# A change to a kernel

A Trainium2 kernel in Tile. Each change is traced through the code before it is run; then its result is given, and at the end why.

## The inputs

From the reference program:

~~~python
D_MODEL = 1024
BATCH = 1
SEQ = 1024
DEPTH = 1
N_MEM = 256
EPS = 1e-6
SSD_D_INNER = D_MODEL
SSD_HEAD_DIM = 64
SSD_HEADS = SSD_D_INNER // SSD_HEAD_DIM
SSD_GROUPS = 4
SSD_HEADS_PER_GROUP = SSD_HEADS // SSD_GROUPS
SSD_STATE = 128
SSD_CONV = 4
SSD_CHUNK = 128
SSD_CONV_DIM = SSD_D_INNER + 2 * SSD_GROUPS * SSD_STATE
DIL_PAIRS = ((128, 1), (512, 4), (2048, 16))
DIL_HEADS_PER_GROUP = 4
DIL_HEAD_DIM = 64
DIL_HEADS = len(DIL_PAIRS) * DIL_HEADS_PER_GROUP
DIL_WIDTH = DIL_HEADS * DIL_HEAD_DIM
DIL_OUT_WIDTH = DIL_HEADS_PER_GROUP * DIL_HEAD_DIM
MEM_HEADS = 4
MEM_HEAD_DIM = 192
MEM_WIDTH = MEM_HEADS * MEM_HEAD_DIM
ROPE_THETA = 500000.0
ROPE_FRACTION = 4
PEER_HEADS = 8
PEER_N_KEYS = 128
PEER_EXPERTS = PEER_N_KEYS * PEER_N_KEYS
PEER_QUERY_DIM = 256
PEER_TOPK = 16
PEER_BLOCK = 64
N_BRANCHES = 3
OFF_Z = 0
OFF_XBC = OFF_Z + SSD_D_INNER
OFF_DT = OFF_XBC + SSD_CONV_DIM
OFF_DQ = OFF_DT + SSD_HEADS
OFF_DK = OFF_DQ + DIL_WIDTH
F32 = jnp.float32
~~~

The reference program's inputs, by name, type and shape:

~~~text
x: float32 [1, 1024, 1024]
mem: float32 [1, 256, 1024]
positions: int32 [1, 1024]
norm_mix_w: float32 [1, 1024]
w_in: float32 [1, 1024, 9232]
ssd_conv_w: float32 [1, 4, 2048]
ssd_conv_b: float32 [1, 2048]
ssd_dt_bias: float32 [1, 16]
ssd_a_log: float32 [1, 16]
ssd_d: float32 [1, 16]
ssd_norm_w: float32 [1, 1024]
dil_q_norm_w: float32 [1, 64]
dil_k_norm_w: float32 [1, 64]
mem_norm_w: float32 [1, 1024]
w_mem_kv: float32 [1, 1024, 1536]
mem_q_norm_w: float32 [1, 192]
mem_k_norm_w: float32 [1, 192]
w_ssd_br: float32 [1, 1024, 1024]
w_dil_br: float32 [1, 256, 1024]
w_mem_br: float32 [1, 768, 1024]
w_out: float32 [1, 1024, 1024]
norm_ffn_w: float32 [1, 1024]
peer_w_query: float32 [1, 1024, 2048]
peer_sub_keys: float32 [1, 8, 2, 128, 128]
peer_down: float32 [1, 16384, 1024]
peer_up: float32 [1, 16384, 1024]
~~~

## The kernel

This version passes the check below. Parts that the changes do not touch are left out, as marked.

~~~python
import math
from contextlib import ExitStack
import numpy as np
import concourse.bass as bass
import concourse.tile as tile
from concourse import mybir
from concourse._compat import with_exitstack
F32 = mybir.dt.float32
F32R = mybir.dt.float32r
I32 = mybir.dt.int32
U32 = mybir.dt.uint32
AF = mybir.ActivationFunctionType
ALU = mybir.AluOpType
AX = mybir.AxisListType
P = 128
D = 1024
S = 1024
HB = 512
NT = 4
NMEM = 256
EPS = 1e-6
OFF_Z = 0
OFF_XBC = 1024
OFF_DT = 3072
OFF_DQ = 3088
OFF_DK = OFF_DQ + 768
OFF_DV = OFF_DK + 768
OFF_MQ = OFF_DV + 768
OFF_GATE = OFF_MQ + 768
TOPK = 16
PAIRS = [(a, min(TOPK, TOPK // (a + 1))) for a in range(TOPK)]
NCAND = sum(n for _, n in PAIRS)
NEG = -1e30
SLAB = 528
C_ID, C_LE, C_GT, C_MCUR, C_MPREV, C_M3C, C_M3P, C_Q2 = 0, 128, 256, 384, 512, 640, 768, 896
C_SEL, C_INV = 1408, 1432
N_CST = 1440
K_ID, K_IOTA, N_KEEP = 0, 128, 256
V_MIX, V_FFN, V_MEM, V_SSD, V_CW, V_CB, V_D = 0, 8, 16, 24, 32, 96, 112
N_VEC = 120
R_DTB, R_ALOG, R_DQ, R_DK, R_MQ, R_MK = 0, 16, 32, 96, 160, 352
N_ROW = 544
def shape_constants():
    c = np.zeros((P, N_CST), np.float32)
    i = np.arange(P)
    row, col = i[:, None], i[None, :]
    c[:, C_ID:C_ID + P] = row == col
    c[:, C_LE:C_LE + P] = row <= col
    c[:, C_GT:C_GT + P] = row > col
    c[:, C_MCUR:C_MCUR + P] = np.where(col <= row, 0.0, NEG)
    c[:, C_MPREV:C_MPREV + P] = np.where(col >= row, 0.0, NEG)
    same = (row % 4) == (col % 4)
    c[:, C_M3C:C_M3C + P] = np.where(same & (col // 4 <= row // 4), 0.0, NEG)
    c[:, C_M3P:C_M3P + P] = np.where(same, 0.0, NEG)
    for r in range(4):
        for p in range(P):
            c[p, C_Q2 + r * P + 4 * (p % 32) + r] = 1.0
    for k in range(6):
        for p in range(P):
            c[p, C_SEL + k * 4 + (k * P + p) // 192] = 1.0
    c[:, C_INV:C_INV + 8] = np.exp(np.float32(-math.log(500000.0) * (2.0 / 16)) * np.arange(8, dtype=np.float32))
    keep = np.zeros((P, N_KEEP), np.float32)
    keep[:, K_ID:K_ID + P] = row == col
    keep[:, K_IOTA:K_IOTA + P] = col
    return c, keep
NA = 2
GATHERED = [t for t in range(8) if t % 4 < (4 - NA if t < 4 else NA)]
DENSE = [t for t in range(8) if t not in GATHERED]
ND = len(DENSE)
HEADS_A = [0, 1], [2, 3]
HEADS_B = [6, 7], [4]
HEADS_C = [], [5]
LAG = 5
SW = 2
AHEAD = 50
KEPT = 14
NSL = 21
URGENT = 299
EVAC = 240
D1, D2, D3, U1, U3, U4, H1, H3, L1, L2, L3, L4, WG = 2.31, 4.4, 4.4, 4.4, 4.4, 1.8, 3.0, 1.98, 9, 3.42, 2.21, 5, 5
DOT_A = 1
SPOOL = 3000
ND_BUFS, NU_BUFS = 4, 3
ND_ROWS, NU_ROWS, PIN = 3, 3, 1
LOW = 0
NWR = 4
NWH = 3
NWORK = 14
GROUP = 4
WT = 16
@with_exitstack
def tile_hybrid_block(ctx: ExitStack, tc: tile.TileContext, keep_d, cst_d, vec_d, row_d, pos_d, xT_d, memT_d, w_in, w_mem_kv,
                      w_ssd_br, w_dil_br, w_mem_br, w_out, w_query, subk_d, down_d, up_d, downT_d, out, taps=None):
    nc = tc.nc
    count = [0]
    blocks = [0]
    turn = [0]
    pe_us = [0.0]
    def pool(name, stack=ctx, space=None, side="left"):
        kw = {"space": space} if space else {}
        if space != bass.MemoryType.DRAM:
            kw.update(side=side, reuse_waits="tile")
        return stack.enter_context(tc.tile_pool(name=name, bufs=1, **kw))
    fixed = pool("fixed")
    gsmall = pool("gsmall")
    upool = pool("upool")
    wpool = pool("wpool")
    small = pool("small")
    rows4 = pool("rows4")
    dram = pool("dram", space=bass.MemoryType.DRAM)
    front_stack = ctx.enter_context(ExitStack())
    early_stack = front_stack.enter_context(ExitStack())
    ffix = pool("ffix", front_stack, side="right")
    fsmall = pool("fsmall", front_stack, side="right")
    slabs = pool("slabs", front_stack, side="right")
    psum = pool("psum", early_stack, space=bass.MemoryType.PSUM)
    psums = {"mm": (psum, 4), "s": (psum, 2), "t": (psum, 2)}
    def new(pl, shape, dt, tag, bufs):
        count[0] += 1
        return pl.tile(shape, dt, tag=tag, name=f"{tag}_{count[0]}", bufs=bufs)
    def slab(dt=F32, width=512):
        return new(slabs, [P, SLAB], dt, "slab", NSL)[:, :width]
    def work(dt=F32, width=512):
        return new(slabs, [P, SLAB], dt, "work", NWORK)[:, :width]
    def uslab(dt=F32, width=512):
        return new(upool, [P, 512], dt, "uslab", 16)[:, :width]
    def tiny(n, dt=F32, tag="tiny", bufs=12):
        return new(small, [P, 64], dt, tag, bufs)[:, :n]
    def tiny2(n, dt=F32, tag="tiny2", bufs=6):
        return new(fsmall if tag in ("tiny2", "dt") else small, [P, 128 if tag == "tiny2" else n], dt, tag, bufs)[:, :n]
    def gtiny(n, dt, tag, bufs):
        return new(gsmall, [P, n], dt, tag, bufs)[:, :n]
    def bank(tag):
        pl, bufs = psums[tag]
        return new(pl, [P, 512], F32, tag, bufs)
    def big_ps():
        return bank("mm")
    def ps(tag=None):
        turn[0] += 1
        return bank(tag if tag and psums[tag][1] else "t" if turn[0] % 2 and psums["t"][1] else "s")
    def cost(ap, rate):
        n = 1
        for x in ap.shape[1:]:
            n *= x
        pe_us[0] += rate * max(n, 64) / 2400.0
    def mm(o, lhsT, rhs, **kw):
        cost(o, 4 if rhs.dtype == F32 else 1)
        return nc.tensor.matmul(o, lhsT, rhs, **kw)
    def tr(o, x, i):
        cost(o, 2)
        nc.tensor.transpose(o, x, i)
    def tap(name, index, ap):
        if taps and name in taps:
            nc.sync.dma_start(taps[name][index], ap)
    keep = fixed.tile([P, N_KEEP], F32, name="keep")
    nc.sync.dma_start(keep, keep_d)
    vec = fixed.tile([P, N_VEC], F32, name="vec")
    nc.sync.dma_start(vec, vec_d)
    ident = keep[:, K_ID:K_ID + P]
    iota = keep[:, K_IOTA:K_IOTA + P]
    cst = ffix.tile([P, N_CST], F32, name="cst")
    nc.sync.dma_start(cst, cst_d)
    row = ffix.tile([P, N_ROW], F32, name="row")
    nc.sync.dma_start(row, row_d.partition_broadcast(P))
    pos_i = ffix.tile([P, 8], I32, name="pos_i")
    nc.sync.dma_start(pos_i, pos_d)
    le = cst[:, C_LE:C_LE + P]
    gt = cst[:, C_GT:C_GT + P]
    ones = ffix.tile([P, P], F32, name="ones")
    nc.gpsimd.memset(ones, 1.0)
    last_w = [None]
    def after_weights():
        return tc.issue_after(last_w[0].ins) if last_w[0] is not None else ExitStack()
    def par(*jobs):
        alive = {i: 0.0 for i in range(len(jobs))}
        got = [None] * len(jobs)
        while alive:
            i = min(alive, key=alive.get)
            try:
                next(jobs[i][0])
                alive[i] += 1.0 / jobs[i][1]
                yield
            except StopIteration as e:
                got[i] = e.value
                del alive[i]
        return got
    def some(gen, n):
        for _ in range(n):
            if next(gen, "end") == "end":
                return
            yield
    def chain(*gens):
        got = []
        for g in gens:
            got.append((yield from g))
        return got
    def rsqrt(src, n, mul, add):
        x = tiny(n)
        nc.vector.tensor_scalar(out=x, in0=src, scalar1=mul, scalar2=add, op0=ALU.mult, op1=ALU.add)
        i = tiny(n, I32)
        nc.vector.tensor_scalar(out=i, in0=x.bitcast(I32), scalar1=1, scalar2=None, op0=ALU.logical_shift_right)
        y = tiny(n)
        nc.vector.tensor_scalar(out=y.bitcast(I32), in0=i, scalar1=-1.0, scalar2=float(0x5F3759DF), op0=ALU.mult, op1=ALU.add)
        t = tiny(n)
        for _ in range(3):
            nc.vector.scalar_tensor_tensor(t, y, -0.5, y, op0=ALU.mult, op1=ALU.mult)
            nc.vector.tensor_tensor(out=t, in0=t, in1=x, op=ALU.mult)
            nc.vector.scalar_tensor_tensor(y, t, 1.5, y, op0=ALU.add, op1=ALU.mult)
        return y
    def split(src, hi, lo, eng=None):
        nc.scalar.copy(hi, src)
        (eng or nc.vector).tensor_tensor(out=lo, in0=src, in1=hi.bitcast(F32), op=ALU.subtract)
    def rms_bcast(chunks, ntile, inv_n, eps, tag=None):
        w = ntile * P
        wide = ps(tag)
        for k, c in enumerate(chunks):
            s = work(width=w)
            nc.scalar.activation(out=s, in_=c, func=AF.Square)
            mm(wide[0:1, 0:w], ones[:, 0:1], s, start=k == 0, stop=k == len(chunks) - 1)
        s = work(width=w)[0:1, :]
        nc.scalar.copy(s, wide[0:1, 0:w])
        ss = ps(tag)
        for i in range(ntile):
            tr(ss[:, i:i + 1], s[:, i * P:(i + 1) * P], ident[0:1, 0:1])
        r = rsqrt(ss[:, 0:ntile], ntile, inv_n, eps)
        b = ps(tag)
        for i in range(ntile):
            mm(b[:, i * P:(i + 1) * P], r[:, i:i + 1].to_broadcast([P, P]), ident, start=True, stop=True)
        return b[:, 0:w]
    def weight_block(w, cols, k0, nk):
        width = sum(n for _, n in cols)
        def block(dt, tag, bufs):
            return new(wpool, [P, 512], dt, tag, bufs)[:, 0:nk * width].rearrange("p (k c) -> p k c", k=nk)
        raw = block(F32, "wraw", NWR)
        at = 0
        for c0, n in cols:
            last_w[0] = nc.sync.dma_start(raw[:, :, at:at + n],
                                          w[k0 * P:(k0 + nk) * P, c0:c0 + n].rearrange("(k p) c -> p k c", p=P))
            at += n
        hi, lo = block(F32R, "whi", NWH), block(F32R, "wlo", NWH)
        with tc.high_priority(offset=URGENT):
            blocks[0] += 1
            split(raw, hi, lo, nc.gpsimd if blocks[0] % SPOOL == 0 else None)
        return hi, lo
    def mm_feat(w, cols, nk, act, evac, before_last=None):
        starts = [c0 + at for c0, n in cols for at in range(0, n, P)]
        wide = 4 if psums["mm"][1] == 4 else 2
        for c0 in range(0, len(starts), wide):
            group = starts[c0:c0 + wide]
            now = []
            for x in group:
                if now and now[-1][0] + now[-1][1] == x:
                    now[-1] = (now[-1][0], now[-1][1] + P)
                else:
                    now.append((x, P))
            step = 4 // len(group)
            acc = [big_ps() for _ in group]
            for k0 in range(0, nk, step):
                hi, lo = weight_block(w, now, k0, step)
                for c in range(len(group)):
                    for k in range(step):
                        ah, al = act[k0 + k]
                        first, last = k0 + k == 0, k0 + k == nk - 1
                        h, l = hi[:, k, c * P:(c + 1) * P], lo[:, k, c * P:(c + 1) * P]
                        mm(acc[c], h, ah, start=first, stop=False)
                        mm(acc[c], h, al, start=False, stop=False)
                        mm(acc[c], l, ah, start=False, stop=last)
                yield
                if before_last and k0 + 2 * step == nk:
                    before_last()
            for c in range(len(group)):
                with tc.high_priority(offset=EVAC):
                    evac(c0 + c, acc[c])
    def mm_tok(w, cols, nk, act, pick, ntile, evac):
        width = sum(n for _, n in cols)
        step = per = 512 // width
        acc = [big_ps()[:, 0:per * width].rearrange("p (i c) -> p i c", i=per) for _ in range(ntile // per)]
        for k0 in range(0, nk, step):
            hi, lo = weight_block(w, cols, k0, step)
            for i in range(ntile):
                for k in range(step):
                    ah, al = pick(act[k0 + k][0], i), pick(act[k0 + k][1], i)
                    first, last = k0 + k == 0, k0 + k == nk - 1
                    o = acc[i // per][:, i % per, :]
                    mm(o, ah, hi[:, k, :], start=first and i % per == 0, stop=False, skip_group_check=True)
                    mm(o, ah, lo[:, k, :], start=False, stop=False, skip_group_check=True)
# ... lines 287 to 291 left out
    def natural(ap, i):
        return ap[:, i * P:(i + 1) * P]
    def by4(ap, i):
        return ap[:, i:HB:4]
    picks = [natural, by4, by4]
    cos16 = ffix.tile([P, 8, 16], F32, name="cos16")
    sin16 = ffix.tile([P, 8, 16], F32, name="sin16")
# ... lines 299 to 315 left out
    PI = 3.1415925
# ... lines 317 to 321 left out
    cw = ffix.tile([P, 80], F32, name="cw")
    nc.vector.tensor_scalar(out=cw, in0=vec[:, V_CW:V_CW + 80], scalar1=0.5, scalar2=None, op0=ALU.mult)
    a_neg = ffix.tile([P, 16], F32, name="a_neg")
    nc.scalar.activation(out=a_neg, in_=row[:, R_ALOG:R_ALOG + 16], func=AF.Exp)
    nc.vector.tensor_scalar(out=a_neg, in0=a_neg, scalar1=-1.0, scalar2=None, op0=ALU.mult)
    mqk = ffix.tile([P, 192], F32, name="mqk")
    nc.vector.tensor_tensor(out=mqk, in0=row[:, R_MQ:R_MQ + 192], in1=row[:, R_MK:R_MK + 192], op=ALU.mult)
    halo = ffix.tile([P, 16, 3], F32, name="halo")
    state = ffix.tile([P, 4, 256], F32, name="state")
# ... lines 331 to 343 left out
    def split_u(xs):
        u = []
        for x in xs:
            hi, lo = uslab(F32R), uslab(F32R)
            split(x, hi, lo)
            u.append((hi, lo))
        return u
    y_park = dram.tile([2, 16, P, HB], F32, name="y_park")
    Y_AT = [0, 8, 10]
    Y_N = [8, 2, 6]
    W_BR = [w_ssd_br, w_dil_br, w_mem_br]
    def park_y(hf, b, k, y):
        nc.sync.dma_start(y_park[hf, Y_AT[b] + k], y)
    def gated(hf, u, q, b, merged):
        gate = [None] * 4
        def take_gate(c, p):
            gate[c] = slab()
            nc.scalar.activation(out=gate[c], in_=p, func=AF.Tanh, scale=0.5)
        def take_branch(c, p):
            if merged[4 * q + c] is None:
                merged[4 * q + c] = gate[c]
                nc.vector.scalar_tensor_tensor(gate[c], gate[c], 1.0, p, op0=ALU.add, op1=ALU.mult)
            else:
                nc.vector.scalar_tensor_tensor(gate[c], gate[c], 1.0, p, op0=ALU.add, op1=ALU.mult)
                m = merged[4 * q + c]
                nc.gpsimd.tensor_tensor(out=m, in0=m, in1=gate[c], op=ALU.add)
        chunks = Splitter(Y_N[b], lambda k: y_park[hf, Y_AT[b] + k])
        yield from mm_feat(w_in, [(OFF_GATE + b * D + q * 512, 512)], 8, u, take_gate, chunks.prepare)
        yield from mm_feat(W_BR[b], [(q * 512, 512)], Y_N[b], chunks, take_branch)
    class Splitter:
        def __init__(self, n, chunk, loads=True):
            self.n, self.chunk, self.loads = n, chunk, loads
            self.raw, self.done = {}, {}
        def fetch(self, k):
            if k < self.n and k not in self.raw:
                self.raw[k] = slab()
                with after_weights():
                    nc.sync.dma_start(self.raw[k], self.chunk(k))
# ... lines 382 to 391 left out
        def __getitem__(self, k):
            self.prepare(k)
            self.prepare(k + 1)
            return self.done[k]
# ... lines 396 to 448 left out
    def ssd_proj(hf, u, g):
        xbc = [None] * 4
        fid = [2 * g, 2 * g + 1, 8 + g, 12 + g]
        def take_xbc(c, pst):
            f = fid[c]
            r = slab(width=515)
            nc.gpsimd.tensor_copy(r[:, 0:3], halo[:, f, :])
            nc.scalar.copy(r[:, 3:515], pst)
            if hf == 0:
                nc.gpsimd.tensor_copy(halo[:, f, :], r[:, 512:515])
            acc = slab()
            nc.scalar.activation(out=acc, in_=r[:, 0:512], func=AF.Identity, scale=cw[:, 4 * f:4 * f + 1], bias=cw[:, 64 + f:65 + f])
            for j in (1, 2, 3):
                nc.vector.scalar_tensor_tensor(acc, r[:, j:j + 512], cw[:, 4 * f + j:4 * f + j + 1], acc,
                                               op0=ALU.mult, op1=ALU.add)
            t = r[:, 0:512]
            nc.scalar.activation(out=t, in_=acc, func=AF.Tanh)
            xbc[c] = acc
            nc.vector.scalar_tensor_tensor(acc, t, 1.0, acc, op0=ALU.add, op1=ALU.mult)
            tap("xbc", (slice(f * P, (f + 1) * P), slice(hf * HB, hf * HB + HB)), acc)
        yield from mm_feat(w_in, [(OFF_XBC + 256 * g, 256), (OFF_XBC + 1024 + 128 * g, 128), (OFF_XBC + 1536 + 128 * g, 128)], 8, u, take_xbc)
        sz = [None] * 2
        def take_z(c, pst):
            sz[c] = slab()
            nc.scalar.activation(out=sz[c], in_=pst, func=AF.Tanh, scale=0.5)
            nc.vector.scalar_tensor_tensor(sz[c], sz[c], 1.0, pst, op0=ALU.add, op1=ALU.mult)
        yield from mm_feat(w_in, [(OFF_Z + 256 * g, 256)], 8, u, take_z)
        return xbc, sz
    def ssd_scan(hf, g, dts, proj):
        (dt, da, dec), (xbc, sz) = dts, proj
        tag = "st"[g % 2]
        y = [work(), work()]
        bT, cT = xbc[2], xbc[3]
        for c in range(NT):
# ... lines 483 to 496 left out
            G = work()
# ... lines 498 to 502 left out
            L = work()
            nc.scalar.activation(out=L, in_=sg, func=AF.Exp)
            nc.vector.tensor_tensor(out=btok[:, 128:256], in0=tp[:, 384:512], in1=le, op=ALU.mult)
            L3 = L.rearrange("p (h s) -> p h s", h=4)
            nc.vector.tensor_tensor(out=L3, in0=L3, in1=btok[:, 128:256].unsqueeze(1).to_broadcast([P, 4, P]), op=ALU.mult)
            yp = ps(tag)
            mm(yp[:, 256:512], cT[:, cols], state[:, g, :], start=True, stop=True, skip_group_check=True)
            for h in range(4):
                mm(yp[:, h * 64:(h + 1) * 64], L3[:, h, :], xd[:, h * 64:(h + 1) * 64], start=True, stop=True, skip_group_check=True)
            yt = G[:, 0:256]
            nc.vector.tensor_tensor(out=yt.rearrange("p (h d) -> p h d", h=4), in0=yp[:, 256:512].rearrange("p (h d) -> p h d", h=4),
# ... lines 514 to 535 left out
    kv_park = dram.tile([3, P, 4, 512], F32, name="kv_park")
    def dil_project(hf, u, g):
        qk = [None] * NT
        ss = tiny(32)
        def take_qk(i, pst):
            qk[i] = slab()
            nc.scalar.copy(qk[i], pst[:, 0, :])
            sq = slab()
            nc.scalar.activation(out=sq, in_=pst[:, 0, :], func=AF.Square)
            nc.vector.tensor_reduce(out=ss[:, i * 8:(i + 1) * 8], in_=sq.rearrange("p (h d) -> p h d", d=64), axis=AX.X, op=ALU.add)
        yield from mm_tok(w_in, [(OFF_DQ + 256 * g, 256), (OFF_DK + 256 * g, 256)], 8, u, natural, NT, take_qk)
        r = rsqrt(ss, 32, 1.0 / 64, EPS)
        for i in range(NT):
            q3 = qk[i].rearrange("p (h d) -> p h d", d=64)
            nc.vector.tensor_tensor(out=q3, in0=q3, in1=r[:, i * 8:(i + 1) * 8].unsqueeze(2).to_broadcast([P, 8, 64]), op=ALU.mult)
            for j, rr in ((0, R_DQ), (1, R_DK)):
                nc.vector.tensor_tensor(out=q3[:, 4 * j:4 * j + 4, :], in0=q3[:, 4 * j:4 * j + 4, :],
                                        in1=row[:, rr:rr + 64].unsqueeze(1).to_broadcast([P, 4, 64]), op=ALU.mult)
            a = tiny2(128).rearrange("p (h d) -> p h d", d=16)
            b = tiny2(128).rearrange("p (h d) -> p h d", d=16)
            tt = hf * NT + i
            nc.vector.tensor_tensor(out=b[:, :, 0:8], in0=q3[:, :, 8:16], in1=sin16[:, tt, 0:8].unsqueeze(1).to_broadcast([P, 8, 8]), op=ALU.mult)
            nc.vector.tensor_tensor(out=b[:, :, 8:16], in0=q3[:, :, 0:8], in1=sin16[:, tt, 8:16].unsqueeze(1).to_broadcast([P, 8, 8]), op=ALU.mult)
            nc.vector.tensor_tensor(out=a, in0=q3[:, :, 0:16], in1=cos16[:, tt, :].unsqueeze(1).to_broadcast([P, 8, 16]), op=ALU.mult)
            nc.vector.tensor_tensor(out=q3[:, :, 0:16], in0=a, in1=b, op=ALU.add)
        vs = [slab(), slab()]
        def take_v(n, pst):
            nc.scalar.copy(vs[n], pst)
        yield from mm_tok(w_in, [(OFF_DV + 256 * g, 256)], 8, u, picks[g], NT, take_v)
        qkT = []
        for ch in range(4):
            tp = ps()
            for i in range(NT):
                tr(tp[:, i * P:(i + 1) * P], qk[i][:, ch * P:(ch + 1) * P], ident)
            dst = slab()
            nc.scalar.copy(dst, tp)
            qkT.append(dst)
            yield
        for i in range(NT):
            kv[hf, g, i] = ([picks[g](k, i) for k in qkT[2:4]], vs[i // 2][:, (i % 2) * 256:(i % 2) * 256 + 256])
        if hf == 0:
            if g:
                for n, t in enumerate(qkT[2:4] + vs):
                    nc.sync.dma_start(kv_park[g, :, n, :], t)
            else:
                for n in range(2):
                    nc.sync.dma_start(kv_park[0, :, 0, n * P:(n + 1) * P], kv[0, 0, NT - 1][0][n])
                nc.sync.dma_start(kv_park[0, :, 0, 256:512], kv[0, 0, NT - 1][1])
        return qkT[0:2]
    def kv_load(g):
# ... lines 586 to 593 left out
        else:
            for i in range(NT):
                kv[0, g, i] = ([picks[g](k, i) for k in ts[0:2]], ts[2 + i // 2][:, (i % 2) * 256:(i % 2) * 256 + 256])
    def unit(hf, g, i, qT, st):
        blocks = [kv[hf, g, i]]
        if g == 0:
# ... lines 600 to 610 left out
        for hp in range(2):
# ... lines 612 to 616 left out
            for hh in range(2):
                h = 2 * hh + hp
                nc.vector.tensor_tensor_reduce(out=pr[hp][:, hh * 256:hh * 256 + nk], in0=sp[:, hh * 256:hh * 256 + nk], in1=mask,
                                               scale=1.0, scalar=NEG, op0=ALU.add, op1=ALU.max, accum_out=st[:, 256 + h:257 + h])
        nc.vector.tensor_scalar(out=nm, in0=st[:, 256:260], scalar1=-0.125, scalar2=None, op0=ALU.mult)
        pT = []
        for hp in range(2):
            for hh in range(2):
                h = 2 * hh + hp
                x = pr[hp][:, hh * 256:hh * 256 + nk]
                nc.scalar.activation(out=x, in_=x, func=AF.Exp, scale=0.125, bias=nm[:, h:h + 1], accum_out=st[:, 260 + h:261 + h])
            tp = ps()
            for hh in range(2):
# ... lines 630 to 636 left out
        for h in range(4):
            for n, (_, v) in enumerate(blocks):
                at = ((h // 2) * nb + n) * P
                mm(op[:, h * 64:(h + 1) * 64], pT[h % 2][:, at:at + P], v[:, h * 64:(h + 1) * 64], start=n == 0, stop=n == nb - 1)
        nc.scalar.copy(st[:, 0:256], op[:, 0:256])
    def join(a, b):
        m, e = tiny(4), tiny(8)
# ... lines 644 to 655 left out
    def states():
        two = [work(width=528), work(width=528)]
        return [two[i // 2][:, (i % 2) * 264:(i % 2) * 264 + 264] for i in range(NT)]
    def dil_units(hf, g, qT, other):
        if hf:
            kv_load(g)
        st = states()
        for i in range(NT):
            unit(hf, g, i, qT, st[i])
            if other:
                join(other[i], st[i])
            yield
        return other or st
    def dil_order(st1):
        nat = states()
        for n in range(NT):
            pp = ps()
            for r in range(4):
                mm(pp[:, 0:264], cst[32 * n:32 * n + 32, C_Q2 + r * P:C_Q2 + (r + 1) * P], st1[r][32 * n:32 * n + 32, :],
                   start=r == 0, stop=r == 3, tile_position=(32 * n, 0))
            nc.scalar.copy(nat[n], pp[:, 0:264])
        return nat
    def dil_close(hf, qT, nat):
        if hf:
            kv_load(0)
        y = [work(), work()]
        for n in range(NT):
            a = work(width=264)
            unit(hf, 0, n, qT, a)
            join(a, nat[n])
            m = tiny(4)
            nc.vector.reciprocal(m, a[:, 260:264])
            a3 = a[:, 0:256].rearrange("p (h d) -> p h d", d=64)
            nc.vector.tensor_tensor(out=a3, in0=a3, in1=m.unsqueeze(2).to_broadcast([P, 4, 64]), op=ALU.mult)
            tap("ydil", (slice(hf * HB + n * P, hf * HB + (n + 1) * P),), a[:, 0:256])
            tp = ps()
            for ch in range(2):
                tr(tp[:, ch * P:(ch + 1) * P], a[:, ch * P:(ch + 1) * P], ident)
            for ch in range(2):
                nc.scalar.copy(y[ch][:, n * P:(n + 1) * P], tp[:, ch * P:(ch + 1) * P])
            yield
        for ch in range(2):
            park_y(hf, 1, ch, y[ch])
    mem_park = dram.tile([2, 3, P, 512], F32, name="mem_park")
# ... lines 700 to 709 left out
            def take_v(i, pst):
                nc.scalar.copy(s[1][:, 256:512] if i == 0 else s[2][:, 0:256], pst[:, 0, 0:256])
                nc.scalar.copy(s[2][:, 256 + i * P:256 + (i + 1) * P], pst[:, 0, 256:384])
            def take_k(i, pst):
                nc.scalar.copy(mk[i][:, 0:384], pst[:, 0, :])
# ... lines 715 to 734 left out
    PIECES = [[(0, 0, 128, 0), (1, 0, 64, 128)], [(2, 0, 128, 256), (1, 64, 64, 192)]]
    def mem_proj(hf, u, j):
        s = []
        for n in range(3):
            t = slab()
            with after_weights():
                nc.sync.dma_start(t, mem_park[j, n])
            s.append(t)
        kT = [s[0][:, 0:256], s[0][:, 256:512], s[1][:, 0:256]]
        mv = [(s[1][:, 256:512], s[2][:, 256:384]), (s[2][:, 0:256], s[2][:, 384:512])]
        qm = [None] * 3
        wide = ps()
        def take(c, pst):
            qm[c] = slab()
            nc.scalar.copy(qm[c], pst)
            sq = slab()
            nc.scalar.activation(out=sq, in_=qm[c], func=AF.Square)
            at = C_SEL + 4 * (3 * j + c) + 2 * j
            mm(wide[0:2, :], cst[:, at:at + 2], sq, start=c == 0, stop=c == 2)
        yield from mm_feat(w_in, [(OFF_MQ + 384 * j, 384)], 8, u, take)
        sT = work()[0:2, :]
        nc.scalar.copy(sT, wide[0:2, :])
        ss = ps()
        for i in range(NT):
            tr(ss[:, i * 2:(i + 1) * 2], natural(sT, i), ident[0:2, 0:2])
        rs = rsqrt(ss[:, 0:8], 8, 1.0, 192 * EPS)
        return qm, rs, kT, mv
    def mem_units(hf, j, proj):
        qm, rs, kT, mv = proj
        y = [work() for _ in range(3)]
        for i0 in (0, 2):
            pr = [work(), work()]
            mx, l = tiny(4), tiny(4)
            for hd in range(2):
                sp = ps()
                for i in range(2):
                    for n, (ch, r0, nr, _) in enumerate(PIECES[hd]):
                        mm(sp[:, i * 256:(i + 1) * 256], qm[ch][r0:r0 + nr, (i0 + i) * P:(i0 + i + 1) * P], kT[ch][r0:r0 + nr, :],
                           start=n == 0, stop=n == 1)
                m2 = mx[:, 2 * hd:2 * hd + 2]
                nc.vector.tensor_reduce(out=m2, in_=sp.rearrange("p (i m) -> p i m", i=2), axis=AX.X, op=ALU.max)
                r2 = rs[:, 2 * i0 + hd:2 * i0 + 4:2]
                nc.vector.scalar_tensor_tensor(m2, m2, -1.0, r2, op0=ALU.mult, op1=ALU.mult)
                for i in range(2):
                    nc.scalar.activation(out=pr[hd][:, i * 256:(i + 1) * 256], in_=sp[:, i * 256:(i + 1) * 256], func=AF.Exp,
                                         scale=r2[:, i:i + 1], bias=m2[:, i:i + 1], accum_out=l[:, 2 * hd + i:2 * hd + i + 1])
            yield
            nc.vector.reciprocal(l, l)
            diag = work()
            nc.vector.tensor_tensor(out=diag.rearrange("p (h t) -> p h t", h=4), in0=ident.unsqueeze(1).to_broadcast([P, 4, P]),
                                    in1=l.unsqueeze(2).to_broadcast([P, 4, P]), op=ALU.mult)
            pT = []
            for hd in range(2):
                tp = ps()
                for i in range(2):
                    for mb in range(2):
                        at = (2 * mb + i) * P
                        mm(tp[:, at:at + P], pr[hd][:, (2 * i + mb) * P:(2 * i + mb + 1) * P], diag[:, (2 * hd + i) * P:(2 * hd + i + 1) * P],
                           start=True, stop=True)
                t = work()
                nc.scalar.copy(t, tp)
                pT.append(t)
            yield
            op = [ps(), ps()]
            for hd in range(2):
                for ch, r0, nr, f0 in PIECES[hd]:
                    for mb in range(2):
                        v = mv[mb][f0 // 256]
                        mm(op[ch // 2][r0:r0 + nr, (ch % 2) * 256:(ch % 2) * 256 + 256], v[:, f0 % 256:f0 % 256 + nr],
                           pT[hd][:, mb * 256:(mb + 1) * 256], start=mb == 0, stop=mb == 1, skip_group_check=True)
            for ch in range(3):
                nc.scalar.copy(y[ch][:, i0 * P:(i0 + 2) * P], op[ch // 2][:, (ch % 2) * 256:(ch % 2) * 256 + 256])
            yield
        for ch in range(3):
            tap("ymem", (slice((3 * j + ch) * P, (3 * j + ch + 1) * P), slice(hf * HB, hf * HB + HB)), y[ch])
            park_y(hf, 2, 3 * j + ch, y[ch])
    h_park = dram.tile([S, D], F32, name="h_park")
    hn_park = dram.tile([S, D], F32, name="hn_park")
    hnT_park = dram.tile([8, P, NA * P], F32, name="hnT_park")
    def close(hf, merged):
        t0 = hf * HB
        h = [None] * 8
        for q in range(2):
            def take(c, pst):
                k = 4 * q + c
                h[k] = slab()
                with after_weights():
                    nc.sync.dma_start(h[k], xT_d[k * P:(k + 1) * P, t0:t0 + HB])
                nc.vector.scalar_tensor_tensor(h[k], pst, 0.5, h[k], op0=ALU.mult, op1=ALU.add)
                tap("h", (slice(k * P, (k + 1) * P), slice(t0, t0 + HB)), h[k])
            yield from mm_feat(w_out, [(q * 512, 512)], 8, Splitter(8, lambda k: merged[k], False), take)
        def park(chunks, dst, tiles):
            for i in tiles:
                for q in range(2):
                    tp = ps()
                    for c in range(4):
                        tr(tp[:, c * P:(c + 1) * P], chunks[4 * q + c][:, i * P:(i + 1) * P], ident)
                    s = work()
                    nc.scalar.copy(s, tp)
                    nc.sync.dma_start(dst[t0 + i * P:t0 + (i + 1) * P, q * 512:(q + 1) * 512], s)
                yield
        b = rms_bcast(h, NT, 1.0 / D, EPS)
        hn = []
        hs = []
        for k in range(8):
            s = slab()
            nc.vector.scalar_tensor_tensor(s, h[k], vec[:, V_FFN + k:V_FFN + k + 1], b, op0=ALU.mult, op1=ALU.mult)
            hi, lo = uslab(F32R), uslab(F32R)
            split(s, hi, lo)
            hn.append((hi, lo))
            hs.append(s)
        if hf == 0:
            for k in range(8):
                nc.sync.dma_start(hnT_park[k], hs[k][:, (4 - NA) * P:])
        yield from park(hs, hn_park, [i for i in range(NT) if hf * NT + i in GATHERED])
        yield from park(h, h_park, range(NT))
        return hn
    def top16(x, v, ix):
        nc.vector.max(out=v[:, 0:8], in_=x)
        nc.vector.max_index(out=ix[:, 0:8], in_max=v[:, 0:8], in_values=x)
        nc.vector.match_replace(out=x, in_to_replace=v[:, 0:8], in_values=x, imm_value=-3e38)
        nc.vector.max(out=v[:, 8:16], in_=x)
        nc.vector.max_index(out=ix[:, 8:16], in_max=v[:, 8:16], in_values=x)
# ... lines 858 to 895 left out
    sc_park = dram.tile([8, 4, P, 512], F32, name="sc_park")
    scored = set()
    def route(hf, hn, aside):
        def project(qd):
            qT = [None] * 4
            def take(c, pst):
                qT[c] = slab()
                nc.scalar.copy(qT[c], pst)
            sk = slab()
            with after_weights():
                nc.sync.dma_start(sk, subk_d[:, qd * 512:(qd + 1) * 512])
            yield from mm_feat(w_query, [(qd * 512, 512)], 8, hn, take)
            return qT, sk
        def scores(qd, got):
            qT, sk = got
            for i in range(NT):
                sp = ps()
# ... lines 913 to 918 left out
                yield
        got = yield from project(0)
        for qd in range(4):
            if qd == 1:
                aside()
            if qd < 3:
                _, got = yield from par((scores(qd, got), NT), (project(qd + 1), 8))
            else:
                yield from scores(qd, got)
    def heads(first, later):
        found = {}
# ... lines 930 to 957 left out
    def slots_for_gather(expert, gate):
        ids = gtiny(2 * P, I32, "ids", 3)
        nc.vector.tensor_copy(ids[:, 0:128], expert)
        tp = ps()
        tr(tp[:, 0:128], expert, ident)
        nc.vector.tensor_copy(ids[:, 128:256], tp[:, 0:128])
        return ids, gate
    zpad = [rows4.tile([P, 4, 4, 32], F32, name=f"zpad{i}") for i in range(2)]
    for z in zpad:
        nc.gpsimd.memset(z, 0.0)
    def row4(tag, bufs):
        return new(rows4, [P, D], F32, tag, bufs)
    def pinned(ins):
        if PIN:
            tc.keep_in_program_order(ins)
    def dots(tt, ids, gate):
# ... lines 974 to 977 left out
        def dot(j, r):
            parts = DOT_A if tt < NT else 1
            w = D // parts
            for n in range(parts):
                c = slice(n * w, (n + 1) * w)
                x = nc.vector.tensor_tensor_reduce(out=r[:, c], in0=r[:, c], in1=hn[:, c], scale=1.0, scalar=act[:, j:j + 1] if n else 0.0,
                                                   op0=ALU.mult, op1=ALU.add, accum_out=act[:, j:j + 1])
                if n == 0:
                    pinned(x)
# ... lines 987 to 997 left out
        coef = gtiny(P, F32, "coef", 2)
# ... lines 999 to 1007 left out
        if len(dots_left) == len(GATHERED) - 1:
            paces["dots"] = D2
        if not dots_left:
            paces["ups"] = U4
    def ups(tt, ids, cT):
        tok = slice(tt * P, (tt + 1) * P)
        c3 = cT.rearrange("p (q j) -> p q j", q=4)
        up = new(up_pool[0], [P, D], F32, "up", 1)
        rows = []
        def diagonal(q, s):
            at = 32 * q + 4 * s
            return zpad[s % 2].rearrange("p j q c -> p (j q c)")[:, at:at + 3 * 129 + 1:129]
        def add(s, jj, q, r):
            if jj == 0 and q == 0:
                for p in range(4):
                    nc.gpsimd.memset(diagonal(p, (s - 2) % 8), 0.0)
                for p in range(4):
                    nc.vector.tensor_copy(diagonal(p, s), c3[:, p, 4 * s:4 * s + 4])
            for hh in range(2):
                x = nc.tensor.matmul(up[32 * q:32 * q + 32, hh * 512:(hh + 1) * 512], zpad[s % 2][:, jj, q, :], r[:, hh * 512:(hh + 1) * 512],
                                     start=s == 0 and jj == 0, stop=s == 7 and jj == 3, tile_position=(0, 32 * q), skip_group_check=True)
                if hh == 0:
                    pinned(x)
            pe_us[0] += 0.41
        for s in range(8):
            for jj in range(4):
                for q in range(4):
                    t = 32 * q + 4 * s + jj
                    extra = not dots_left and t % 2
                    r = row4("rowd", ND_BUFS) if extra else row4("rowu", NU_BUFS)
                    nc.gpsimd.indirect_dma_start(out=r, out_offset=None, in_=up_d,
                                                 in_offset=bass.IndirectOffsetOnAxis(ap=ids[:, 128 + t:129 + t], axis=0))
                    rows.append((s, jj, q, r))
                    if len(rows) == (NU_ROWS if dots_left else 2 * NU_ROWS):
                        add(*rows.pop(0))
                    yield
        for x in rows:
            add(*x)
        h = row4("rowu", NU_BUFS)
        nc.sync.dma_start(h, h_park[tok, :])
        nc.vector.tensor_tensor(out=h, in0=h, in1=up, op=ALU.add)
        nc.sync.dma_start(out[tok, :], h)
    NB = ND * P // WT
    w_park = dram.tile([NB, P, P, WT], F32, name="w_park")
    def gates_of(d, expert, gate, alloc, ps, hot, stage_of):
        t, slots = alloc(), alloc()
        ei = gtiny(P, I32, "ei", 1)
        nc.vector.tensor_copy(ei, expert)
        nc.vector.tensor_scalar(out=ei, in0=ei, scalar1=7, scalar2=None, op0=ALU.logical_shift_right)
        nc.vector.tensor_copy(t[:, 0:128], ei)
        nc.vector.scalar_tensor_tensor(t[:, 128:256], t[:, 0:128], -128.0, expert, op0=ALU.mult, op1=ALU.add)
        tp = ps()
        for n, x in enumerate((t[:, 0:128], t[:, 128:256], gate)):
            tr(tp[:, n * P:(n + 1) * P], x, ident)
        nc.scalar.copy(slots[:, 0:384], tp[:, 0:384])
        nc.scalar.activation(out=t[:, 0:384], in_=tp[:, 0:384], func=AF.Copy, scale=-1.0)
        yield
        sl = slots[:, 0:384].rearrange("p (n t) -> p n t", n=3)
        iota4 = iota.unsqueeze(1).to_broadcast([P, 4, P])
        todo = []
        def product():
            (o2, og), stage, b, t4 = todo.pop(0)
            pw = ps()
            for tq in range(4):
                pinned(mm(pw[:, tq * P:(tq + 1) * P], o2[:, tq, :], og[:, tq, :], start=True, stop=True))
            for c0, n, part in stage:
                nc.scalar.copy(part[:, :, t4 * 4:t4 * 4 + 4], pw.rearrange("p (t c) -> p c t", t=4)[:, c0:c0 + n, :])
            if t4 == WT // 4 - 1:
                for c0, n, part in stage:
                    nc.sync.dma_start(w_park[d * (P // WT) + b, :, c0:c0 + n, :], part)
        for b in range(P // WT):
            stage = stage_of(b)
            for t4 in range(WT // 4):
                t0 = b * WT + t4 * 4
                def of(n):
                    return sl[:, n, t0:t0 + 4].unsqueeze(2).to_broadcast([P, 4, P])
                o2, og = (hot(n).rearrange("p (t c) -> p t c", t=4) for n in range(2))
                nc.vector.tensor_tensor(out=o2, in0=iota4, in1=of(1), op=ALU.is_equal)
                if d >= NA:
                    nc.vector.tensor_tensor(out=og, in0=iota4, in1=of(0), op=ALU.is_equal)
                    for tq in range(4):
                        nc.scalar.activation(out=og[:, tq, :], in_=og[:, tq, :], func=AF.Copy, scale=sl[:, 2, t0 + tq:t0 + tq + 1])
                for tq in range(4) if d < NA else ():
                    x = t0 + tq
                    nc.scalar.activation(out=og[:, tq, :], in_=iota, func=AF.Abs, bias=t[:, x:x + 1])
                    nc.scalar.activation(out=og[:, tq, :], in_=og[:, tq, :], func=AF.Relu, scale=t[:, 256 + x:257 + x], bias=slots[:, 256 + x:257 + x])
                todo.append(((o2, og), stage, b, t4))
                if len(todo) == 2:
                    product()
                yield
        product()
    def dense(hn, dpool):
        NW = ND * P
        def dslab(dt=F32):
            return new(dpool, [P, NW], dt, "coef", 16)
        acc = []
        for n, tt in enumerate(DENSE):
            a = new(dpool, [P, D], F32, f"acc{n}", 1)
            with after_weights():
                nc.sync.dma_start(a, h_park[tt * P:(tt + 1) * P, :])
            acc.append(a)
        for k in range(8):
            x = dslab()[:, 0:NA * P]
            with after_weights():
                nc.sync.dma_start(x, hnT_park[k])
            split(x, hn[k][0][:, 0:NA * P], hn[k][1][:, 0:NA * P])
        def hidden(c, behind=False):
            p = ps()[:, 0:NW]
            for k0 in (0, 4):
                raw = new(wpool, [P, 512], F32, "wraw", NWR)
                last_w[0] = nc.sync.dma_start(raw.rearrange("p (k e) -> p k e", k=4), downT_d[c][:, k0:k0 + 4, :])
                hi, lo = new(wpool, [P, 512], F32R, "whi", NWH), new(wpool, [P, 512], F32R, "wlo", NWH)
                split(raw, hi, lo)
                for k in range(4):
                    ah, al = hn[k0 + k]
                    h, l = natural(hi, k), natural(lo, k)
                    x = mm(p, h, ah, start=k0 + k == 0, stop=False)
                    if behind and k0 + k == 0:
                        pinned(x)
                    mm(p, h, al, start=False, stop=False)
                    mm(p, l, ah, start=False, stop=k0 + k == 7)
            g = dslab() if LAG < c < KEPT else new(dpool, [P, NW], F32, "g", LAG + 1)
            nc.scalar.activation(out=g, in_=p, func=AF.Gelu)
            if KEPT <= c < AHEAD:
                nc.sync.dma_start(g_park[c], g)
            return g
        def parked(c):
            g = new(dpool, [P, NW], F32, "g", LAG + 1)
            nc.sync.dma_start(g, g_park[c])
            return g
        ahead = {}
        g_park = dram.tile([P, P, NW], F32, name="g_park")
        def begin():
            for c in range(LAG + 1, AHEAD):
                g = hidden(c)
                if c < KEPT:
                    ahead[c] = g
                yield
        def gates():
            stages = new(dpool, [P, 2, P, WT], F32, "wbig", 2)
            hots = new(dpool, [P, 8, NW], F32, "wbig", 2)
            step = [0]
            def hot(n):
                step[0] += n == 0
                return hots[:, 2 * (step[0] % 4) + n, :]
            for d, tt in enumerate(DENSE):
                if tt >= NT:
                    while tt not in routed:
                        next(sides[-1][0])
                        yield
                    yield from gates_of(d, *routed[tt], dslab, big_ps, hot, lambda b: [(0, P, stages[:, b % 2])])
        paces.update(dots=D3, ups=U3, heads=H3, later=L3)
        yield from par((gates(), 66), (begin(), AHEAD - LAG - 1))
        for c in range(LAG + 1):
            ahead[c] = hidden(c, True)
            yield
        wbig = [None]
        paces.update(later=L4)
        sides.append([heads(*HEADS_C), pe_us[0]])
        def product(c):
            g = ahead.pop(c)
            if c % 8 == 0:
                wbig[0] = new(dpool, [P, NB, 8, WT], F32, "wbig", 2)
                last_w[0] = nc.sync.dma_start(wbig[0], w_park[:, :, c:c + 8, :].rearrange("b p c t -> p b c t"))
            g3 = g.rearrange("p (b t) -> p b t", t=WT)
            nc.vector.tensor_tensor(out=g3, in0=g3, in1=wbig[0][:, :, c % 8, :], op=ALU.mult)
            hi, lo = dslab(F32R), dslab(F32R)
            split(g, hi, lo)
            return hi, lo
        for c0 in range(0, P, GROUP):
            coef = [None] * GROUP
            for dh in range(2):
                o = [big_ps() for _ in range(ND)]
                for j in range(GROUP):
                    c = c0 + j
                    if dh == 0:
                        if KEPT <= c + LAG < P:
                            ahead[c + LAG] = (parked if c + LAG < AHEAD else hidden)(c + LAG)
                        coef[j] = product(c)
                    raw = new(wpool, [P, 512], F32, "wraw", NWR)
                    last_w[0] = nc.sync.dma_start(raw, up_d[c * P:(c + 1) * P, dh * 512:(dh + 1) * 512])
                    hi = new(wpool, [P, 512], F32R, "whi", NWH)
                    lo = new(wpool, [P, 512], F32R, "wlo", NWH)
                    split(raw, hi, lo)
                    ch, cl = coef[j]
                    for n in range(ND):
                        mm(o[n], natural(ch, n), hi, start=j == 0, stop=False)
                        mm(o[n], natural(ch, n), lo, start=False, stop=False)
                        mm(o[n], natural(cl, n), hi, start=False, stop=j == GROUP - 1)
                    yield
                for n in range(ND):
                    a = acc[n][:, dh * 512:(dh + 1) * 512]
                    nc.vector.tensor_tensor(out=a, in0=a, in1=o[n], op=ALU.add)
        for n, tt in enumerate(DENSE):
            nc.sync.dma_start(out[tt * P:(tt + 1) * P, :], acc[n])
    def ssd(hf, u, last):
        dts, proj = yield from chain(ssd_dt(hf, u), ssd_proj(hf, u, 0))
        for g in range(4):
            beside = (ssd_proj(hf, u, g + 1), 12) if g < 3 else last
            _, proj = yield from par((ssd_scan(hf, g, dts, proj), 4), beside)
        return proj
    def attend(hf, u, mp):
        _, mp = yield from par((mem_units(hf, 0, mp), 6), (mem_proj(hf, u, 1), 8))
        _, q1 = yield from par((mem_units(hf, 1, mp), 6), (dil_project(hf, u, 1), 16))
        st, q2 = yield from par((dil_units(hf, 1, q1, None), 4), (dil_project(hf, u, 2), 16))
        _, q0 = yield from par((dil_units(hf, 2, q2, st), 4), (dil_project(hf, u, 0), 16))
        return q0, dil_order(st)
    def sums_begin():
        early_stack.close()
        later = pool("later_ps", front_stack, space=bass.MemoryType.PSUM)
        psums.update(mm=(later, 4), s=(later, 2), t=(later, 0))
        up_pool.append(pool("up_pool", space=bass.MemoryType.PSUM, side="right"))
    def front(hf, u, before):
        merged = [None] * 8
        mp = (yield from ssd(hf, u, (chain(*before, mem_proj(hf, u, 0)), 8 + 34 * len(before))))[-1]
        if hf and SW == 1:
            sums_begin()
        q0, nat = yield from attend(hf, u, mp)
        if hf and SW == 2:
            sums_begin()
        yield from par((dil_close(hf, q0, nat), 4), (gated(hf, u, 0, 0, merged), 16))
        if hf:
            if SW == 3:
                sums_begin()
            early.append(PE_(early_gates()))
            paces.update(later=L2)
            sides.append([early[0], pe_us[0]])
        for q, b in ((0, 2), (0, 1), (1, 0), (1, 2), (1, 1)):
            yield from gated(hf, u, q, b, merged)
        kv.clear()
        return merged
    queue, ready, routed = [], [], {}
    dots_left = list(GATHERED)
    paces = {}
    IDLE = 1.0
    sides = []
    def early_gates():
        def stage_of(b):
            return [(32 * k, 32, work().rearrange("p (c t) -> p c t", t=WT)) for k in range(4)]
        for d, tt in enumerate(DENSE):
            if tt < NT:
                while tt not in routed:
                    yield IDLE
                for _ in gates_of(d, *routed[tt], work, ps, lambda n: work(), stage_of):
                    yield paces["gates"]
    def behind(steps):
        while True:
            prev = next((i for i in reversed(nc.cur_bb.bb.instructions) if i.engine == mybir.EngineType.DVE), None)
            with tc.issue_after(prev):
                step = next(steps, None)
            if step is None:
                return
            yield step
    def gathers(todo, job, pace):
        while True:
            if todo and (job is dots or up_pool):
                for _ in job(*todo.pop(0)):
                    yield paces[pace]
            else:
                yield IDLE
    no = lambda x: x
    PA, PB, PE_ = no, no, no
    def main():
        u = split_u(norm_u(xT_d, 0, HB, V_MIX))
        merged = yield from front(0, u, [mem_prepare()])
        del u
        hn = yield from close(0, merged)
        xs = []
        paces.update(dots=D1, ups=U1, heads=H1, later=L1, gates=WG)
        sides.append([PA(heads(*HEADS_A)), pe_us[0]])
        yield from route(0, hn, lambda: xs.extend(norm_u(xT_d, HB, HB, V_MIX)))
        del hn
        sides.append([gathers(queue, dots, "dots"), pe_us[0]])
        sides.append([gathers(ready, ups, "ups"), pe_us[0]])
        u = split_u(xs)
        merged = yield from front(1, u, [])
        del u, xs
        hn = yield from close(1, merged)
        while len(routed) < NA:
            next(sides[0][0])
        for _ in early[0]:
            pass
        sides.append([PB(heads(*HEADS_B)), pe_us[0]])
        yield from route(1, hn, lambda: None)
        front_stack.close()
        last = pool("last_ps", space=bass.MemoryType.PSUM)
        psums.update(mm=(last, 4), s=(last, 2))
        yield from dense(hn, pool("dpool", side="right"))
    up_pool, early = [], []
    for _ in main():
        for side in list(sides):
            while side[1] <= pe_us[0]:
                with tc.high_priority(offset=-LOW):
                    step = next(side[0], None)
                if step is None:
                    sides.remove(side)
                    break
                side[1] += step
    busy = True
    while busy:
        busy = any([next(side[0], IDLE) != IDLE for side in sides]) or queue or ready
def _layout(inp):
    def f(a):
        return np.ascontiguousarray(a)
    def per(v, n):
        return np.asarray(v).reshape(n, P).T
    cst, keep = shape_constants()
    vec = np.concatenate(
        [per(inp["norm_mix_w"][0], 8), per(inp["norm_ffn_w"][0], 8), per(inp["mem_norm_w"][0], 8), per(inp["ssd_norm_w"][0], 8),
         np.asarray(inp["ssd_conv_w"][0]).reshape(4, 16, P).transpose(2, 1, 0).reshape(P, 64), per(inp["ssd_conv_b"][0], 16),
         per(np.repeat(np.asarray(inp["ssd_d"][0]), 64), 8)], axis=1)
    rows = np.concatenate([np.asarray(inp[n][0]) for n in
                           ("ssd_dt_bias", "ssd_a_log", "dil_q_norm_w", "dil_k_norm_w", "mem_q_norm_w", "mem_k_norm_w")])
    down = np.asarray(inp["peer_down"][0])
    return {
        "keep": keep, "cst": cst, "vec": f(vec), "rows": f(rows), "pos": f(np.asarray(inp["positions"])[0].reshape(8, P).T),
        "xT": f(np.asarray(inp["x"])[0].T), "memT": f(np.asarray(inp["mem"])[0].T), "w_in": f(inp["w_in"][0]),
        "w_mem_kv": f(inp["w_mem_kv"][0]), "w_ssd_br": f(inp["w_ssd_br"][0]), "w_dil_br": f(inp["w_dil_br"][0]),
        "w_mem_br": f(inp["w_mem_br"][0]), "w_out": f(inp["w_out"][0]), "w_query": f(inp["peer_w_query"][0]),
        "subk": f(np.asarray(inp["peer_sub_keys"])[0].reshape(16, P, P).transpose(2, 0, 1).reshape(P, 16 * P)),
        "down": f(down), "up": f(inp["peer_up"][0]),
        "downT": f(down.reshape(P, P, 8, P).transpose(0, 3, 2, 1)),
    }
def kernel(**inputs):
    import concourse.bacc as _bacc
    from concourse.bass_utils import run_bass_kernel_spmd as _run
    nc = _bacc.Bacc("TRN2", target_bir_lowering=False, num_devices=1)
    arrays, args = {}, []
    for name, a in _layout(inputs).items():
        arrays[f"in_{name}_dram"] = a
        args.append(nc.dram_tensor(f"in_{name}_dram", a.shape, mybir.dt.from_np(a.dtype), kind="ExternalInput").ap())
    args.append(nc.dram_tensor("out_0_dram", (S, D), F32, kind="ExternalOutput").ap())
    with tile.TileContext(nc) as tc:
        tile_hybrid_block(tc, *args)
    r = _run(nc, [arrays], core_ids=[0])
    return r.results[0]["out_0_dram"].reshape(1, S, D)
~~~

## The check

Each version is built for the chip and then run in the instruction-level simulator with its race detector on. The run must end, and the outputs must be finite and agree with the reference within bounds. A version can fail by a data race, a semaphore race, a deadlock, NaN or inf, wrong values, a read of memory that it has not written, or a refusal by the build. The simulator fills memory that was never written with NaN and refuses most reads of bytes that still belong to an earlier tile. Tile gives a tile its slot at its first write; tiles of one tag take their slots in the order in which the code first writes them, while other ready work may be reordered; a deadlock over slots is found when the kernel is built. The race detector takes semaphore waits and drains, with what follows from them, as order. Queue order serves between TensorE's matmuls and transposes, except in the row-tile case below; on another engine it does not order a compute instruction's write after an earlier compute instruction's read, whatever the distance. It also counts as data races, when nothing orders them, two engines on one PSUM bank and 32-partition quadrant, reads included; two matmuls from different row tiles of one tiling mode into one bank and quadrant; and two Pool instructions in which different Q7 cores both read or both write the same 16 partitions, the cores being counted from each operand's start partition. A wait on an engine's compute instruction covers its earlier compute instructions. Most reads of SBUF or PSUM bytes last written under another tensor's name are refused, padding included.

## Change 1, to the kernel above

~~~diff
--- before.py
+++ after.py
@@ -72,12 +72,12 @@
 HEADS_C = [], [5]
 LAG = 5
 SW = 2
-AHEAD = 50
-KEPT = 14
+AHEAD = 24
+KEPT = 16
 NSL = 21
 URGENT = 299
 EVAC = 240
-D1, D2, D3, U1, U3, U4, H1, H3, L1, L2, L3, L4, WG = 2.31, 4.4, 4.4, 4.4, 4.4, 1.8, 3.0, 1.98, 9, 3.42, 2.21, 5, 5
+D1, D2, D3, U1, U3, U4, H1, H3, L1, L2, L3, L4, WG = 2.31, 4.4, 4.4, 4.4, 4.4, 1.26, 3.0, 3.88, 9, 3.58, 2.52, 5, 5
 DOT_A = 1
 SPOOL = 3000
 ND_BUFS, NU_BUFS = 4, 3
~~~

### Trace

1. The diff, hunk by hunk.
   - `AHEAD` 50 → 24: range of `begin()`, its `par` weight, the split between `parked` and `hidden`, rows of `g_park` used.
   - `KEPT` 14 → 16: which hidden tiles take tag "coef" (16 slots, `dslab`) instead of "g" (`LAG + 1` = 6 slots), and which rows are parked.
   - `U4` 1.8 → 1.26, `H3` 1.98 → 3.88, `L3` 3.42 → 3.58, `L4` 2.21 → 2.52: side-job pace only. No shape changes.

2. Coverage of `ahead`. `LAG` = 5, so `begin()` runs c = 6..23. Tiles c = 6..15 go into `ahead`; c = 16..23 are stored by `nc.sync.dma_start(g_park[c], g)`. The next loop fills c = 0..5. In the product loop the fetch condition is `KEPT <= c + LAG < P`: at c = 11 it calls `parked(16)`, at c = 18 `parked(23)`, at c = 19 `hidden(24)`, at c = 122 `hidden(127)`. Every `ahead.pop(c)` for 0..127 has one producer, and every row of `g_park` read is written earlier under that same name. Indices close.

3. Tag "g", 6 slots. In `begin()` only c = 16..23 take it, each released after its store. Then c = 0..5 fill all six. From c = 11 on, one is fetched per popped tile; at that point 0..5 have been consumed, so at most six are live (16..21 when c = 16 is about to be popped). No overrun there.

4. The paces. `side[1] += step` changes only how often a side generator advances. In `gates()`, `while tt not in routed: next(sides[-1][0])` drives the heads forward itself when `H3` makes them late. With `HEADS_B = [6, 7], [4]`, tiles 6 and 7 are the ones needed. This closes for the printed part; the body of `heads` is partly left out.

5. Tag "coef" before the products. Is there room in 16 slots? The eight `x = dslab()` loads of `hnT_park` are each released after their `split`. `g = dslab() if LAG < c < KEPT` now takes c = 6..15, ten tiles, against c = 6..13, eight, before. `gates_of` takes `t, slots = alloc(), alloc()`: DENSE is [2, 3, 6, 7], and `gates()` serves 6 and 7, so two tiles each, four if they overlap. 10 + 4 = 14 ≤ 16. This phase fits, and the gate tiles are released after their last readers.

6. Tag "coef" in the first group, c0 = 0, GROUP = 4. At `dh == 0`, `coef[j] = product(c)` runs for c = 0..3, each with `hi, lo = dslab(F32R), dslab(F32R)`. The popped tiles 0..3 are of tag "g" and return no "coef" slot. Held on entry: 10 (c = 6..15).
   - j = 0: 12 held.
   - j = 1: 14.
   - j = 2: 16, full.
   - j = 3: `hi` needs a 17th slot, `lo` an 18th.
   
   With the old value the count was 8 + 8 = 16, an exact fit.

7. Can any of the 16 be released in time? Two families hold them.
   - Kept tiles 6..15: the first last-reader is `product(6)`, whose `split(g, hi, lo)` writes its own "coef" tiles. Those come later in code order than `product(3)`'s, and tiles of one tag are first written in code order. So tile 6 cannot be released before `product(3)` has slots.
   - `coef[0..2]`: they are read again at `dh == 1`, in `natural(ch, n)` and `natural(cl, n)`. So each stays until those matmuls.

8. Could the `dh == 1` matmuls for j = 0 be moved ahead of `product(3)`, freeing two slots? They write `o = [big_ps() for _ in range(ND)]`, four tiles of tag "mm". `psums.update(mm=(last, 4), ...)` gives exactly four banks, all held by the `dh == 0` accumulators. Each of those closes at `stop=j == GROUP - 1`, the matmul with `coef[3]`, and is then added to `acc`. So the second half's banks wait on `coef[3]`, and `coef[3]` waits on a slot that only the second half can free. The cycle closes: `product(3)` hi → slot of `coef[0]` → `dh == 1` matmul → "mm" bank → `dh == 0`, j = 3 matmul → `product(3)` hi.

9. Do reordering or timing avoid it? The ten kept tiles are all written in `begin()`, and their slots precede the products' in tag order. The demand is 18 for 16 slots whatever the paces, so no schedule escapes.

10. Weighing. Indices, `g_park`, tag "g" and the paces hold. The certain fault is the "coef" tag in the first dense product group, two slots short with a cycle through the "mm" banks. Being a slot cycle, it is to be found when the kernel is built, before any value is computed. The forecast is a deadlock.

Verdict before the run: it deadlocks (chance of passing: 3 in 100).

### Result

The version deadlocked.

~~~text
DeadlockException: Deadlock detected!
Tile coef_4880_23451 (needed by I-23453, InstTensorCopy from kernel.py::211) is waiting for a slot of tag 'coef' of pool 'dpool' (bufs=16); all of that tag's slots are held by coef_4408_20516, coef_4425_20595, coef_4440_20693, coef_4455_20772, coef_4472_20870, coef_4489_20969, coef_4507_21052, coef_4522_21151, coef_4545_21250, coef_4560_21376, coef_4855_23343, coef_4856_23344, coef_4868_23389, coef_4869_23390, coef_4874_23423, coef_4875_23424.
Tile g_5043_24253 (needed by I-24254, InstDMACopy from kernel.py::1136) is waiting for a slot of tag 'g' of pool 'dpool' (bufs=6); all of that tag's slots are held by g_4825_23204, g_4836_23260, g_4847_23323, g_4991_23989, g_5026_24178, g_5035_24217.
Tile rowu_4898_23538 (needed by I-23541, InstDMACopy from kernel.py::1038) is waiting for a slot of tag 'rowu' of pool 'rows4' (bufs=3); all of that tag's slots are held by rowu_4861_23370, rowu_4873_23411, rowu_4885_23473.
Tile mm_4886_23488 (needed by I-23498, InstMatmult from kernel.py::148) is waiting for a slot of tag 'mm' of pool 'last_ps' (bufs=4); all of that tag's slots are held by mm_4850_23336, mm_4851_23337, mm_4852_23338, mm_4853_23339.
Tile whi_4900_23551 (needed by I-23553, InstTensorCopy from kernel.py::211) is waiting for a slot of tag 'whi' of pool 'wpool' (bufs=3); all of that tag's slots are held by whi_4883_23457, whi_4891_23494, whi_4895_23517.
Tile wraw_4930_23700 (needed by I-23701, InstDMACopy from kernel.py::1188) is waiting for a slot of tag 'wraw' of pool 'wpool' (bufs=4); all of that tag's slots are held by wraw_4899_23549, wraw_4903_23573, wraw_4915_23628, wraw_4924_23671.
Tile rowd_4918_23646 (needed by I-23649, InstDMACopy from kernel.py::990) is waiting for a slot of tag 'rowd' of pool 'rows4' (bufs=4); all of that tag's slots are held by rowd_4803_23100, rowd_4893_23510, rowd_4897_23533, rowd_4906_23591.
[cut]
~~~

## Trying a fix

Step 6 found it: `coef_4880_23451`, needed by a copy, is the `hi` of `product(3)`; ten holders, `coef_4408_20516` to `coef_4560_21376`, are kept tiles, six are `coef[0..2]`. `KEPT = 16` set it off. Restoring 14 leaves eight kept tiles and needs no SBUF. The message is cut.

~~~diff
--- before.py
+++ after.py
@@ -74,5 +74,5 @@
 SW = 2
 AHEAD = 24
-KEPT = 16
+KEPT = 14
 NSL = 21
 URGENT = 299
~~~

Eight kept tiles, c = 6..13, plus four `hi`/`lo` pairs make exactly 16 "coef" slots. Rows 14..23 of `g_park` are stored and fetched again from c = 9 on; at most six "g" tiles are live. The shorter `begin()` and the slower `H3` remain: heads for tile 4 may now overlap those for tile 5, through lines partly left out, which could hide a second slot cycle. A pass is the likelier outcome. Chance of passing: 84 in 100.

The patched version passed the check.

The pass confirms the count: eight kept tiles and four `hi`/`lo` pairs fit the 16 "coef" slots. The patched version was not run on a chip. The patch cures the fault and adds no order; it gives up the rise of `KEPT`, so tiles 14 and 15 go through `g_park` again. `AHEAD = 24` and the paces passed together, none tested alone. The forecast's overlap of heads was a guess at left-out lines; no second cycle showed.

## Why change 1 failed

The rule is in the code: all tiles of tag "coef" of pool `dpool` share the 16 slots of `dslab`, so the kept tiles plus the largest working set of one product group must not exceed 16 when the group frees none before its last request. Before the change, `KEPT = 14` kept this by an exact fit, eight plus eight. At 50 or at 24 `AHEAD` lies above `KEPT`, so it plays no part in that count.

On a chip. The build stops while the instructions are being ordered, so no program exists and nothing reaches a chip.

The trace in hindsight. Steps 6 to 8 decided it: the count up to 16 with two more wanted, then the cycle through the four "mm" banks. One detail is false: step 1 misnames two paces. Counted along the tuple, `L2` goes from 3.42 to 3.58 and `L3` from 2.21 to 2.52, while `L4` stays at 5. They are paces all the same, and the verdict does not rest on their names. The full "g" tag in the message does not contradict step 3: three tiles appear to be the unconsumed c = 3..5 and three are later ones, held up behind the stalled products. Step 4 leaned on `heads`, partly left out, and the failing build stopped before the paces could be tested. The patched version kept all the new paces and passed, which bears step 4 out for them in that version.

To carry over. When a constant moves more long-lived tiles into a tag that also serves a working group, add the kept tiles to the most the group holds at once and compare with the tag's slots. Then check whether the group can free any slot before its last request.
